# A change to a kernel

A Trainium2 kernel in Tile for eight cores. Each change is traced through the code before it is run; then its result is given, and at the end why.

## The inputs

From the reference program:

~~~python
D_MODEL = 1024
BATCH = 1
SEQ = 256
DEPTH = 2
N_A_LAYERS = DEPTH // 2
N_B_LAYERS = DEPTH - N_A_LAYERS
HG_HEADS = 8
HG_DK = D_MODEL // HG_HEADS
HG_DV = D_MODEL // HG_HEADS
HG_KEY = HG_HEADS * HG_DK
HG_VAL = HG_HEADS * HG_DV
HG_CHUNK = 64
ATT_HEADS = 8
ATT_HD = D_MODEL // ATT_HEADS
ATT_SCALE = ATT_HD ** -0.5
MOBA_BLOCK = 256
MOBA_TOPK = 3
Q_CHUNK = 16
NUM_BUCKETS = 32
MAX_DISTANCE = 1024
N_GROUPS = 4
EXPERTS_PER_GROUP = 8
N_EXPERTS = N_GROUPS * EXPERTS_PER_GROUP
EXPERT_TOPK = 2
EXPERT_FF = D_MODEL // 2
ROW_BLOCK = 128
EPS = 1e-6
kernel_name = 'hgrn2_moba_yoco_hmoe'
_drawn_inputs = setup_float32
def setup_float32(seed: int = 0) -> dict:
    key = jax.random.key(0)
    ks = jax.random.split(key, 24)
    def nrm(k, shape, scale):
        return jax.random.normal(k, shape, jnp.float32) * scale
    res = (2.0 * DEPTH) ** -0.5
    return {
        'x': nrm(ks[0], (BATCH, SEQ, D_MODEL), 1.0),
        'mix_norm': 1.0 + nrm(ks[1], (DEPTH, D_MODEL), 0.05),
        'ffn_norm': 1.0 + nrm(ks[2], (DEPTH, D_MODEL), 0.05),
        'hg_w_in': nrm(ks[3], (N_A_LAYERS, D_MODEL, 2 * HG_KEY + 2 * HG_VAL), D_MODEL ** -0.5),
        'hg_lb': nrm(ks[4], (N_A_LAYERS + 1, HG_KEY), 0.5),
        'hg_o_norm': 1.0 + nrm(ks[5], (N_A_LAYERS, HG_DV), 0.05),
        'hg_w_out': nrm(ks[6], (N_A_LAYERS, HG_VAL, D_MODEL), HG_VAL ** -0.5 * res),
        'kv_norm': 1.0 + nrm(ks[7], (D_MODEL,), 0.05),
        'w_kv': nrm(ks[8], (D_MODEL, 2 * ATT_HEADS * ATT_HD), D_MODEL ** -0.5),
        'k_norm': 1.0 + nrm(ks[9], (ATT_HD,), 0.05),
        'att_w_q': nrm(ks[10], (N_B_LAYERS, D_MODEL, ATT_HEADS * ATT_HD), D_MODEL ** -0.5),
        'q_norm': 1.0 + nrm(ks[11], (N_B_LAYERS, ATT_HD), 0.05),
        'att_w_o': nrm(ks[12], (N_B_LAYERS, ATT_HEADS * ATT_HD, D_MODEL), (ATT_HEADS * ATT_HD) ** -0.5 * res),
        'rel_bias': nrm(ks[13], (NUM_BUCKETS, ATT_HEADS), 0.5),
        'moe_w_group': nrm(ks[14], (DEPTH, D_MODEL, N_GROUPS), D_MODEL ** -0.5),
        'moe_b_group': nrm(ks[15], (DEPTH, N_GROUPS), 0.01),
        'moe_w_expert': nrm(ks[16], (DEPTH, D_MODEL, N_EXPERTS), D_MODEL ** -0.5),
        'moe_b_expert': nrm(ks[17], (DEPTH, N_EXPERTS), 0.01),
        'moe_w_in': nrm(ks[18], (DEPTH, N_EXPERTS, D_MODEL, 2 * EXPERT_FF), D_MODEL ** -0.5),
        'moe_w_out': nrm(ks[19], (DEPTH, N_EXPERTS, EXPERT_FF, D_MODEL), EXPERT_FF ** -0.5 * res),
    }
def setup_float32(seed=0):
    import zlib
    import numpy as np
    out = dict(_drawn_inputs(seed))
    spreads = {}
    factors = {'kv_norm': 4.582,
     'k_norm': 8.0,
     'q_norm': 5.829,
     'moe_b_group': 6.703,
     'moe_b_expert': 5.332}
    for name, (base, spread) in spreads.items():
        noise = np.random.default_rng([zlib.crc32(name.encode()), seed]).standard_normal(out[name].shape)
        drawn = base * np.exp(spread * noise) if base else spread * noise
        out[name] = __import__('jax').numpy.asarray(drawn.astype(out[name].dtype))
    for name, factor in factors.items():
        out[name] = (out[name] * factor).astype(out[name].dtype)
    return out
def setup_inputs():
    return {k: jnp.asarray(v).astype(jnp.bfloat16) for k, v in setup_float32(0).items()}
~~~

## The kernel

This version passes the check below.

~~~python
import numpy as np
import ml_dtypes
import concourse.bass as bass
from concourse import mybir
BF = mybir.dt.bfloat16
F32 = mybir.dt.float32
FR = mybir.dt.float32r
F16 = mybir.dt.float16
ALL = ("core_a", "core_b", "hbm")
RG = [list(range(8))]
AF = mybir.ActivationFunctionType
ALU = mybir.AluOpType
AX = mybir.AxisListType
EPS = 1e-6
FMIN = 0.004
BSTART = [0, 1, 2, 3, 4, 5, 6, 7, 8, 9, 10, 11, 12, 13, 14, 15, 16, 21, 27, 35, 46, 59, 77, 99, 128, 166, 216]
def input_shard_spec():
    return {
        "hg_lb": (None, ALL),
        "hg_w_out": (None, ALL, None),
        "att_w_q": (None, None, ALL),
        "att_w_o": (None, ALL, None),
        "rel_bias": (None, ALL),
        "moe_w_in": (None, ALL, None, None),
        "moe_w_out": (None, ALL, None, None),
    }
def _consts():
    p = np.arange(128)
    parts = {}
    parts["ident"] = np.eye(128)
    parts["anti"] = np.eye(128)[::-1]
    parts["ustrict"] = (p[:, None] < p[None, :]).astype(float)
    t = np.arange(256)
    m0 = (t[None, :] >= p[:, None]).astype(float)
    parts["cmask"] = m0
    i16 = np.arange(16)
    nm = np.where(i16[None, :] <= i16[:, None], 0.0, -30000.0).reshape(1, 256)
    parts["dmask"] = np.repeat(nm, 128, 0)
    parts["iota"] = np.repeat(np.arange(64)[None], 128, 0)
    parts["sel"] = (p[:, None] % 16 == np.arange(32)[None, :]).astype(float)
    off, pos = 0, {}
    for k, v in parts.items():
        pos[k] = (off, v.shape[1])
        off += v.shape[1]
    return np.concatenate(list(parts.values()), 1).astype(ml_dtypes.bfloat16), pos
def _bias_onehot():
    o = np.zeros((33, 384), np.float32)
    for i in range(384):
        d = 255 - i
        if d < 0:
            o[32, i] = -1e30
        else:
            b = max(k for k in range(27) if BSTART[k] <= d)
            o[b, i] = 1.0
    return o.astype(ml_dtypes.bfloat16)
def kernel(tc, ins, outs):
    nc = tc.nc
    V, S, G, T, SP = nc.vector, nc.scalar, nc.gpsimd, nc.tensor, nc.sync
    cnp, cpos = _consts()
    cdram = nc.inline_tensor(cnp, name="cst")
    ohdram = nc.inline_tensor(_bias_onehot(), name="boh")
    out = outs[0]
    pid = nc.sync.partition_id()
    from contextlib import ExitStack
    with ExitStack() as es:
        cp = es.enter_context(tc.sbuf_pool(name="cp", bufs=1))
        wp = es.enter_context(tc.sbuf_pool(name="wp", bufs=1))
        sb = es.enter_context(tc.sbuf_pool(name="sb", bufs=1))
        dr = es.enter_context(tc.tile_pool(name="dr", bufs=1, space=bass.MemoryType.DRAM))
        pp = es.enter_context(tc.psum_pool(name="pp", bufs=8))
        def psf(name):
            return pp.tile([128, 512], F32, name=name, tag="ps")
        def psb(name):
            return pp.tile([128, 1024], BF, name=name, tag="ps")
        def act6():
            i = mybir.InstLoadActFuncSet(name=nc.get_next_instruction_name(), act_func_set_id=6, engine=mybir.EngineType.Activation)
            return S.add_instruction(i)
        def after(x, y):
            tc.add_manual_dep(x.ins, y.ins.name, mybir.DependencyInfo(mybir.DependencyClass.Sync, mybir.DependencyReason.DATA), reason="order")
        ncst = cnp.shape[1]
        cst = cp.tile([128, ncst], BF, name="cst")
        xa = sb.tile([128, 2, 1024], BF, name="xa", tag="part")
        xsrc = ins["x"][0].rearrange("(a p) d -> p a d", a=2)
        SP.dma_start(out=xa[:, 0], in_=xsrc[:, 0])
        SP.dma_start(out=xa[:, 1], in_=xsrc[:, 1])
        SP.dma_start(out=cst[:, 0:128], in_=cdram[:, 0:128])
        nv = sb.tile([45, 128], BF, name="nv")
        SP.dma_start(out=nv[0:16], in_=ins["mix_norm"].rearrange("l (j p) -> (l j) p", p=128))
        SP.dma_start(out=nv[16:32], in_=ins["ffn_norm"].rearrange("l (j p) -> (l j) p", p=128))
        SP.dma_start(out=nv[32:40], in_=ins["kv_norm"].rearrange("(j p) -> j p", p=128))
        SP.dma_start(out=nv[40:42], in_=ins["hg_lb"][:, :])
        SP.dma_start(out=nv[42:43], in_=ins["hg_o_norm"][:, :])
        SP.dma_start(out=nv[43:44], in_=ins["q_norm"][:, :])
        SP.dma_start(out=nv[44:45], in_=ins["k_norm"].rearrange("(l c) -> l c", l=1))
        win = sb.tile([128, 8, 4, 128], BF, name="win", tag="win")
        wsrc = ins["hg_w_in"][0].rearrange("(j p) (s c) -> p j s c", j=8, s=4)
        for s_ in (1, 3, 0, 2):
            SP.dma_start(out=win[:, :, s_], in_=wsrc[:, :, s_, bass.ds(pid * 128, 128)])
        SP.dma_start(out=cst[:, 128:], in_=cdram[:, 128:])
        mset = {}
        for name, val in (("o1024", 1.0 / 1024), ("o128", 1.0 / 128), ("ones", 1.0)):
            mset[name] = cp.tile([128, 128], BF, name=name)
            G.memset(mset[name][:], val)
        def C(name, n=None):
            if name in mset:
                return mset[name][:, 0:n or 128]
            o, w = cpos[name]
            return cst[:, o:o + (n or w)]
        with nc.allow_non_contiguous_dma(reason="small vectors"):
            xo = sb.tile([32, 1024], BF, name="xo", tag="u2k")
            for a in range(2):
                SP.dma_start(out=xo[a * 16:(a + 1) * 16], in_=ins["x"][0, bass.ds(pid * 16 + a * 128, 16), :])
            wrb, rb = [], []
            for l in range(2):
                t = cp.tile([128, 8, 36], BF, name=f"wrb{l}")
                SP.dma_start(out=t[:, :, 0:4], in_=ins["moe_w_group"][l].rearrange("(j p) e -> p j e", j=8))
                SP.dma_start(out=t[:, :, 4:36], in_=ins["moe_w_expert"][l].rearrange("(j p) e -> p j e", j=8))
                wrb.append(t)
                t = cp.tile([32, 36], BF, name=f"rb{l}")
                SP.dma_start(out=t[:, 0:4], in_=ins["moe_b_group"][l:l + 1].to_broadcast([32, 4]))
                SP.dma_start(out=t[:, 4:36], in_=ins["moe_b_expert"][l:l + 1].to_broadcast([32, 32]))
                rb.append(t)
            relb = cp.tile([33, 1], BF, name="relb")
            G.memset(relb[:], 1.0)
            SP.dma_start(out=relb[0:32], in_=ins["rel_bias"][:, :])
            boh = cp.tile([33, 384], BF, name="boh")
            SP.dma_start(out=boh[:], in_=ohdram[:, :])
            vr = psf("vr")
            T.matmul(vr[0:1, 0:384], relb[:], boh[:], start=True, stop=True)
            vrow = sb.tile([1, 384], BF, name="vrow")
            V.tensor_copy(vrow[:], vr[0:1, 0:384])
            vd = dr.tile([1, 384], BF, name="vd")
            S.dma_start(out=vd[:], in_=vrow[:])
            H = cp.tile([128, 2, 256], BF, name="H")
            for a in range(2):
                vap = vd[0:1, 0:256]
                S.dma_start(out=H[:, a, 0:128 * (a + 1)], in_=bass.AP(vap.tensor, vap.offset + 128 - 128 * a, [[1, 128], [1, 128 * (a + 1)]]))
        wi, wo = {}, {}
        NSLOT = 16
        WINDOW = 4
        flight = []
        def stream(dst, src):
            d = SP.dma_start(out=dst, in_=src)
            if len(flight) >= WINDOW:
                tc.add_manual_dep(d.ins, flight[-WINDOW].ins.name,
                                  mybir.DependencyInfo(mybir.DependencyClass.Sync, mybir.DependencyReason.DATA),
                                  reason="bounded stream")
            flight.append(d)
        def wchunk(i, name):
            return wp.tile([128, 4, 1024], BF, name=name, tag=f"w{i % NSLOT}")
        def load_expert(l, e):
            i = (l * 4 + e) * 3
            src = ins["moe_w_in"][l, e].rearrange("(j p) f -> p j f", j=8)
            halves = []
            for c in range(2):
                t = wchunk(i + c, f"wi{l}{e}{c}")
                for h in range(4):
                    stream(t[:, h], src[:, 4 * c + h])
                halves.append(t)
            b = wchunk(i + 2, f"wo{l}{e}")
            src = ins["moe_w_out"][l, e].rearrange("(f p) d -> p f d", p=128)
            for h in range(4):
                stream(b[:, h], src[:, h])
            wi[l, e], wo[l, e] = halves, b
        who = cp.tile([128, 1024], BF, name="who")
        stream(who[:], ins["hg_w_out"][0])
        wao = cp.tile([128, 1024], BF, name="wao")
        for e in range(4):
            load_expert(0, e)
        ld6 = act6()
        nvp = psb("nvp")
        T.transpose(nvp[:, 0:45], nv[:], C("ident", 45)[0:45])
        nvT = cp.tile([128, 45], F32, name="nvT")
        V.tensor_copy(nvT[:], nvp[:, 0:45])
        ffn = [nvT[:, 16 + 8 * l:24 + 8 * l] for l in range(2)]
        mxn, kvn = nvT[:, 8:16], nvT[:, 32:40]
        lbd = cp.tile([128, 4], F32, name="lbd")
        V.tensor_tensor(lbd[:, 0:1], nvT[:, 41:42], nvT[:, 40:41], ALU.subtract)
        S.activation(lbd[:, 1:2], lbd[:, 0:1], AF.Exp)
        lbr = cp.tile([128, 4], F32, name="lbr")
        V.tensor_scalar(lbd[:, 2:3], lbd[:, 1:2], 1.0, None, ALU.add)
        V.reciprocal(lbr[:, 3:4], lbd[:, 2:3])
        V.tensor_scalar(lbr[:, 0:1], lbr[:, 3:4], FMIN, None, ALU.max)
        V.tensor_scalar(lbr[:, 1:2], lbr[:, 3:4], -1.0, 1.0, ALU.mult, ALU.add)
        vec = nvT[:, 42:45]
        G.tensor_scalar(nvT[:, 43:44], nvT[:, 43:44], float(128.0 ** -0.5), None, ALU.mult)
        wr = []
        for l in range(2):
            t = cp.tile([128, 8, 36], F32, name=f"wr{l}")
            G.tensor_tensor(t[:], wrb[l][:], ffn[l].unsqueeze(2).to_broadcast([128, 8, 36]), ALU.mult)
            wr.append(t)
        onesf = cp.tile([128, 1], F32, name="onesf")
        G.memset(onesf[:], 1.0)
        epst = cp.tile([128, 1], F32, name="epst")
        G.memset(epst[:], EPS)
        def rsqrt(dst, src, tmp, scale=1.0):
            S.activation(tmp, src, AF.Ln, bias=epst[0:tmp.shape[0]], scale=scale)
            S.activation(dst, tmp, AF.Exp, scale=-0.5)
        ss = sb.tile([128, 2], F32, name="ss")
        junk = sb.tile([128, 1024], BF, name="junk", tag="hrow")
        hT0 = sb.tile([128, 8, 256], F16, name="hT0", tag="b4c")
        idh = cp.tile([128, 128], F16, name="idh")
        G.tensor_copy(idh[:], C("ident"))
        for a in range(2):
            S.activation(junk[:], xa[:, a], AF.Square, accum_out=ss[:, a:a + 1])
        rs0 = sb.tile([128, 2], F32, name="rs0")
        xn = sb.tile([128, 2, 1024], F16, name="xn", tag="b4b")
        rr = sb.tile([128, 2], F32, name="rr")
        for a in range(2):
            rsqrt(rr[:, a:a + 1], ss[:, a:a + 1], rs0[:, a:a + 1], 1.0 / 1024)
            V.tensor_scalar(xn[:, a], xa[:, a], rr[:, a:a + 1], None, ALU.mult)
            pt = pp.tile([128, 1024], F16, name=f"xt{a}", tag="ps")
            ptv = pt[:].rearrange("p (j t) -> p j t", j=8)
            for j in range(8):
                T.transpose(ptv[:, j], xn[:, a, j * 128:(j + 1) * 128], idh[:])
            V.tensor_tensor(hT0[:, :, a * 128:(a + 1) * 128], ptv, nvT[:, 0:8].unsqueeze(2).to_broadcast([128, 8, 128]), ALU.mult)
        fg = psf("fg")
        qv = psf("qv")
        for dst, s_ in ((fg[:, 0:256], 1), (fg[:, 256:512], 3), (qv[:, 0:256], 0)):
            for j in range(8):
                T.matmul(dst, win[:, j, s_], hT0[:, j], start=j == 0, stop=j == 7)
        for a in range(2):
            for j in range(8):
                T.matmul(qv[:, 256 + a * 128:384 + a * 128], hT0[:, j, a * 128:(a + 1) * 128], win[:, j, 2], start=j == 0, stop=j == 7)
        xres = cp.tile([128, 8, 32], F32, name="xres0", tag="xr0")
        pt = psb("xot")
        ptv = pt[:, 0:256].rearrange("p (j t) -> p j t", j=8)
        for j in range(8):
            T.transpose(ptv[:, j], xo[:, j * 128:(j + 1) * 128], C("ident", 32)[0:32])
        V.tensor_copy(xres[:], ptv)
        kD = sb.tile([128, 16, 256], FR, name="kD", tag="win")
        G.memset(kD[:, 0:4, 64:128].bitcast(F32), 0.0)
        G.memset(kD[:, 8:12, 192:256].bitcast(F32), 0.0)
        ef = sb.tile([128, 2, 256], F32, name="ef", tag="e2k")
        u = sb.tile([128, 2, 256], F32, name="u", tag="u2k")
        lf = sb.tile([128, 256], F32, name="lf", tag="t1a")
        kk = sb.tile([128, 256], F32, name="kk", tag="t1b")
        fgv = fg[:].rearrange("p (s t) -> p s t", s=2)
        for i in range(2):
            S.activation(ef[:, i], fgv[:, i], AF.Exp, scale=-1.0)
            V.tensor_scalar(ef[:, i], ef[:, i], 1e30, None, ALU.min)
            S.activation(u[:, i], ef[:, i], AF.Ln, bias=1.0)
            if i == 0:
                S.activation(lf[:], ef[:, 0], AF.Ln, bias=1.0, scale=lbr[:, 0:1])
                V.tensor_tensor(lf[:], lf[:], u[:, 0], ALU.subtract)
            S.activation(u[:, i], u[:, i], AF.Exp, scale=-1.0)
        V.tensor_scalar(kk[:], u[:, 0], -1.0, 1.0, ALU.mult, ALU.add)
        V.tensor_scalar(kk[:], kk[:], lbr[:, 1:2], None, ALU.mult)
        bb = sb.tile([128, 16, 16], F32, name="bb")
        V.tensor_tensor_scan(bb[:].rearrange("p i r -> p (i r)"), onesf[:].to_broadcast([128, 256]), lf[:], 0.0, ALU.mult, ALU.add)
        bl = sb.tile([128, 16, 16], F32, name="bl", tag="t1a")
        V.tensor_tensor(bl[:], bb[:], bb[:, :, 7:8].to_broadcast([128, 16, 16]), ALU.subtract)
        pv = sb.tile([128, 16], F32, name="pv")
        G.tensor_copy(pv[:], bb[:, :, 7])
        dd = sb.tile([128, 16, 16], F32, name="dd", tag="dd")
        G.tensor_tensor(dd[:], pv[:].unsqueeze(2).to_broadcast([128, 16, 16]), pv[:].unsqueeze(1).to_broadcast([128, 16, 16]), ALU.subtract)
        G.tensor_tensor(dd[:], dd[:], C("dmask").rearrange("p (i r) -> p i r", i=16), ALU.add)
        eqk = sb.tile([128, 2, 256], F32, name="eqk", tag="e2k")
        D = sb.tile([128, 16, 16], F32, name="D", tag="D")
        blf = bl[:].rearrange("p i r -> p (i r)")
        S.activation(eqk[:, 0], blf, AF.Exp, scale=-1.0)
        S.activation(eqk[:, 1], blf, AF.Exp)
        S.activation(D[:], dd[:], AF.Exp)
        V.tensor_tensor(kk[:], kk[:], eqk[:, 0], ALU.mult)
        kl = kk[:].rearrange("p (i r) -> p i r", r=16)
        qs = sb.tile([128, 256], FR, name="qs", tag="xo")
        V.scalar_tensor_tensor(qs[:], qv[:, 0:256], float(128.0 ** -0.5), eqk[:, 1], ALU.mult, ALU.mult)
        vv = sb.tile([128, 256], FR, name="vv", tag="vv")
        S.copy(vv[:], qv[:, 256:512])
        gon = sb.tile([128, 256], F32, name="gon", tag="gon")
        V.scalar_tensor_tensor(gon[:], fg[:, 256:512], vec[:, 0:1], u[:, 1], ALU.mult, ALU.mult)
        kDv = kD[:].rearrange("p i (j r) -> p i j r", r=16)
        for g, eng in ((0, V), (1, G), (2, G), (3, V)):
            nJ = 4 * (g + 1)
            eng.tensor_tensor(
                kDv[:, 4 * g:4 * g + 4, 0:nJ],
                kl[:, 0:nJ].unsqueeze(1).to_broadcast([128, 4, nJ, 16]),
                D[:, 4 * g:4 * g + 4, 0:nJ].unsqueeze(3).to_broadcast([128, 4, nJ, 16]),
                ALU.mult)
        sc = psf("sc")
        for I in range(16):
            T.matmul(sc[:, 16 * I:16 * I + 16], kD[:, I, 0:128], qs[:, 16 * I:16 * I + 16], start=True, stop=True)
            if I >= 8:
                T.matmul(sc[:, 128 + 16 * I:144 + 16 * I], kD[:, I, 128:256], qs[:, 16 * I:16 * I + 16], start=True, stop=True)
        sT = sb.tile([128, 384], FR, name="sT")
        V.tensor_tensor(sT[:, 0:256], sc[:, 0:256], C("cmask"), ALU.mult)
        V.tensor_tensor(sT[:, 256:384], sc[:, 256:384], C("cmask", 128), ALU.mult)
        oT = psf("oT")
        T.matmul(oT[:, 0:256], vv[:, 0:128], sT[:, 0:256], start=True, stop=False)
        T.matmul(oT[:, 128:256], vv[:, 128:256], sT[:, 256:384], start=False, stop=True)
        osq = sb.tile([128, 256], BF, name="osq", tag="osq")
        S.activation(osq[:], oT[:, 0:256], AF.Square)
        om = psf("om")
        T.matmul(om[:, 0:256], C("o128"), osq[:], start=True, stop=True)
        orr = sb.tile([128, 256], F32, name="orr", tag="t1a")
        rsqrt(orr[:], om[:, 0:256], orr[:])
        ogf = sb.tile([128, 256], F32, name="ogf", tag="t1b")
        V.tensor_tensor(ogf[:], oT[:, 0:256], gon[:], ALU.mult)
        og = sb.tile([128, 256], F16, name="og", tag="og")
        V.tensor_tensor(og[:], ogf[:], orr[:], ALU.mult)
        def project_out(ogT, w, part):
            for a in range(2):
                for h in range(2):
                    ps = psf(f"po{a}{h}")
                    T.matmul(ps[:], ogT[:, a * 128:(a + 1) * 128], w[:, h * 512:(h + 1) * 512], start=True, stop=True)
                    if h == 0:
                        S.copy(part[:, a, 0:512], ps[:])
                    else:
                        V.tensor_copy(part[:, a, 512:1024], ps[:])
        def a2a_sum(part, xold, tag):
            rcv = sb.tile([128, 2, 1024], F16, name=f"rcv{tag}", tag="b4b")
            with tc.collective(replica_groups=RG, shared_outs=[rcv[:]], sems=1) as cc:
                (recv,) = cc.sems
                inc = cc.remote_dma_broadcast_einops(rcv[:], part[:], remote_sem=recv, rearrange="R (S q) a c -> S (R q) a c")
                cc.wait_inc(recv, inc, acquire=[rcv[:]])
            ps = psf(f"as{tag}")
            psv = ps[:, 0:256].rearrange("p (j t) -> p j t", j=8)
            for j in range(8):
                for a in range(2):
                    T.matmul(psv[:, j, a * 16:(a + 1) * 16], rcv[:, a, j * 128:(j + 1) * 128], C("sel", 16), start=True, stop=True)
            xnew = cp.tile([128, 8, 32], F32, name=f"xres{tag}", tag="xr" + ("0" if tag[0] == "m" else "1"))
            V.tensor_tensor(xnew[:], xold[:], psv, ALU.add)
            return xnew
        def rstd_T(x, tag):
            sq = sb.tile([128, 256], BF, name=f"sq{tag}", tag="sq")
            S.activation(sq[:], x[:].rearrange("p j t -> p (j t)"), AF.Square)
            ps = psf(f"ms{tag}")
            for j in range(8):
                T.matmul(ps[:, 0:32], C("o1024"), sq[:, j * 32:(j + 1) * 32], start=j == 0, stop=j == 7)
            r = sb.tile([128, 32], F32, name=f"rs{tag}", tag="rst")
            rsqrt(r[:], ps[:, 0:32], r[:])
            return r[:].unsqueeze(1).to_broadcast([128, 8, 32])
        def moe(l, x):
            r = rstd_T(x, f"m{l}")
            xnf = sb.tile([128, 8, 32], F32, name=f"xnf{l}", tag="xnf")
            V.tensor_tensor(xnf[:], x[:], r, ALU.mult)
            lg = psf(f"lg{l}")
            for j in range(8):
                T.matmul(lg[0:32, 0:36], xnf[:, j], wr[l][:, j], start=j == 0, stop=j == 7)
            hT = sb.tile([128, 8, 32], BF, name=f"hT{l}", tag="hTb")
            V.tensor_tensor(hT[:], xnf[:], ffn[l].unsqueeze(2).to_broadcast([128, 8, 32]), ALU.mult)
            pt = psb(f"ht{l}")
            for j in range(8):
                T.transpose(pt[0:32, j * 128:(j + 1) * 128], hT[:, j], C("ident"))
            hrow = sb.tile([32, 1024], BF, name=f"hrow{l}", tag="hrow")
            S.copy(hrow[:, 0:512], pt[0:32, 0:512])
            V.tensor_copy(hrow[:, 512:1024], pt[0:32, 512:1024])
            hall = sb.tile([128, 2, 1024], BF, name=f"hall{l}", tag="b4a")
            with tc.collective(replica_groups=RG, shared_outs=[hall[:]], sems=1) as cc:
                (recv,) = cc.sems
                inc = cc.remote_dma_broadcast_einops(hall[:], hrow[:], remote_sem=recv, repeat="R (a q) c -> S (R q) a c", sizes={"a": 2})
                cc.wait_inc(recv, inc, acquire=[hall[:]])
            lgs = sb.tile([32, 36], F32, name=f"lgs{l}", tag="lgs")
            V.tensor_tensor(lgs[:], lg[0:32, 0:36], rb[l][:], ALU.add)
            gm = sb.tile([32, 8], F32, name=f"gm{l}", tag="gm")
            V.tensor_reduce(gm[:, 0:1], lgs[:, 0:4], axis=AX.X, op=ALU.max)
            geq = sb.tile([32, 4], F32, name=f"geq{l}", tag="geq")
            V.tensor_scalar(geq[:], lgs[:, 0:4], gm[:, 0:1], 1e30, ALU.is_lt, ALU.mult)
            em = sb.tile([32, 4, 8], F32, name=f"em{l}", tag="em")
            V.tensor_tensor(em[:], lgs[:, 4:36].rearrange("t (g e) -> t g e", g=4), geq[:].unsqueeze(2).to_broadcast([32, 4, 8]), ALU.subtract)
            emf = em[:].rearrange("t g e -> t (g e)")
            m8 = sb.tile([32, 8], F32, name=f"m8{l}", tag="m8")
            V.max(m8[:], emf)
            ng = sb.tile([32, 4], F32, name=f"ng{l}", tag="ng")
            V.tensor_scalar(ng[:, 0:1], gm[:, 0:1], -1.0, None, ALU.mult)
            V.tensor_scalar(ng[:, 1:2], m8[:, 0:1], -1.0, None, ALU.mult)
            eg = sb.tile([32, 4], F32, name=f"eg{l}", tag="eg")
            gs = sb.tile([32, 4], F32, name=f"gs{l}", tag="gs")
            S.activation(eg[:], lgs[:, 0:4], AF.Exp, bias=ng[:, 0:1], accum_out=gs[:, 0:1])
            e2 = sb.tile([32, 2], F32, name=f"e2{l}", tag="e2")
            S.activation(e2[:, 0:1], m8[:, 1:2], AF.Exp, bias=ng[:, 1:2])
            ee = sb.tile([32, 32], F32, name=f"ee{l}", tag="ee")
            S.activation(ee[:], emf, AF.Exp, bias=ng[:, 1:2])
            S.activation(e2[:, 1:2], ee[:, 0:1], AF.Silu)
            V.scalar_tensor_tensor(gs[:, 1:2], e2[:, 0:1], 1.0, gs[:, 0:1], ALU.add, ALU.mult)
            V.reciprocal(gs[:, 2:3], gs[:, 1:2])
            sel = sb.tile([32, 32], F32, name=f"sel{l}", tag="selw")
            V.tensor_scalar(sel[:], emf, m8[:, 1:2], gs[:, 2:3], ALU.is_ge, ALU.mult)
            wd = sb.tile([32, 32], F32, name=f"wd{l}", tag="wd")
            V.tensor_tensor(wd[:], sel[:], ee[:], ALU.mult)
            W4 = sb.tile([128, 2, 4], F32, name=f"W4{l}", tag="W4")
            with tc.collective(replica_groups=RG, shared_outs=[W4[:]], sems=1) as cc:
                (recv,) = cc.sems
                inc = cc.remote_dma_broadcast_einops(W4[:], wd[:], remote_sem=recv, rearrange="R (a q) (S e) -> S (R q) a e", sizes={"a": 2})
                cc.wait_inc(recv, inc, acquire=[W4[:]])
            W4f = W4[:].rearrange("p a e -> p (a e)")
            M = sb.tile([128, 8], BF, name=f"M{l}", tag="M")
            V.tensor_scalar(M[:], W4f, 0.0, None, ALU.is_gt)
            pos = psf(f"pos{l}")
            T.matmul(pos[:, 0:8], C("ustrict"), M[:], start=True, stop=False)
            T.matmul(pos[:, 4:8], C("ones"), M[:, 0:4], start=False, stop=True)
            posm = sb.tile([128, 8], F32, name=f"posm{l}", tag="posm")
            V.tensor_scalar(posm[:], W4f, 0.0, 1000.0, ALU.is_le, ALU.mult)
            V.tensor_tensor(posm[:], posm[:], pos[:, 0:8], ALU.add)
            Sm = sb.tile([128, 8, 64], BF, name=f"Sm{l}", tag="Sm")
            V.tensor_tensor(Sm[:], C("iota").unsqueeze(1).to_broadcast([128, 8, 64]), posm[:].unsqueeze(2).to_broadcast([128, 8, 64]), ALU.is_equal)
            Sw = sb.tile([128, 8, 64], BF, name=f"Sw{l}", tag="Sw")
            G.tensor_tensor(Sw[:], Sm[:], W4f.unsqueeze(2).to_broadcast([128, 8, 64]), ALU.mult)
            xe = sb.tile([128, 8, 256], BF, name=f"xe{l}", tag="b4b")
            for jj in range(4):
                ps = psf(f"xd{l}{jj}")
                for k in range(2):
                    j = 2 * jj + k
                    for a in range(2):
                        T.matmul(ps[:, k * 256:(k + 1) * 256], hall[:, a, j * 128:(j + 1) * 128],
                                 Sm[:, a * 4:(a + 1) * 4].rearrange("p e s -> p (e s)"), start=a == 0, stop=a == 1)
                dst = xe[:, 2 * jj:2 * jj + 2].rearrange("p k s -> p (k s)")
                if jj % 2 == 0:
                    S.copy(dst, ps[:])
                else:
                    V.tensor_copy(dst, ps[:])
            ptw = psb(f"swt{l}")
            for a in range(2):
                for pr in range(2):
                    T.transpose(ptw[:, pr * 256 + a * 128:pr * 256 + (a + 1) * 128],
                                Sw[:, a * 4 + pr * 2:a * 4 + pr * 2 + 2].rearrange("p e s -> p (e s)"), C("ident"))
            SwT = sb.tile([128, 2, 256], BF, name=f"SwT{l}", tag="SwT")
            S.copy(SwT[:].rearrange("p a b -> p (a b)"), ptw[:, 0:512])
            ys = sb.tile([128, 2, 1024], BF, name=f"ys{l}", tag="b4c")
            acts = []
            for e in range(4):
                hu = psf(f"hu{l}{e}")
                for fb in range(8):
                    for j in range(8):
                        T.matmul(hu[:, fb * 64:(fb + 1) * 64], wi[l, e][j // 4][:, j % 4, fb * 128:(fb + 1) * 128],
                                 xe[:, j, e * 64:(e + 1) * 64], start=j == 0, stop=j == 7)
                th = sb.tile([128, 256], F32, name=f"th{l}{e}", tag=("t1a", "t1b")[e % 2])
                si = S.activation(th[:], hu[:, 0:256], AF.Silu)
                if e == 3 and l == 0:
                    ld = act6()
                    after(ld, si)
                ac = sb.tile([128, 4, 64], BF, name=f"ac{l}{e}", tag=f"ac{e}")
                V.tensor_tensor(ac[:].rearrange("p f s -> p (f s)"), th[:], hu[:, 256:512], ALU.mult)
                acts.append(ac)
                if e % 2 == 1:
                    pr = e // 2
                    for h in range(2):
                        py = psf(f"y{l}{pr}{h}")
                        for fb in range(4):
                            for k in range(2):
                                T.matmul(py[k * 64:(k + 1) * 64, :], acts[pr * 2 + k][:, fb], wo[l, pr * 2 + k][:, fb, h * 512:(h + 1) * 512],
                                         start=fb == 0, stop=fb == 3)
                        dst = ys[:, pr, h * 512:(h + 1) * 512]
                        src = py[:]
                        if h == 0:
                            S.copy(dst, src)
                        else:
                            V.tensor_copy(dst, src)
            part = sb.tile([128, 2, 1024], F16, name=f"pm{l}", tag="part")
            for a in range(2):
                for h in range(2):
                    ps = psf(f"cb{l}{a}{h}")
                    for pr in range(2):
                        T.matmul(ps[:], SwT[:, pr, a * 128:(a + 1) * 128], ys[:, pr, h * 512:(h + 1) * 512], start=pr == 0, stop=pr == 1)
                    if h == 0:
                        S.copy(part[:, a, 0:512], ps[:])
                    else:
                        V.tensor_copy(part[:, a, 512:1024], ps[:])
            return a2a_sum(part, x, f"m{l}")
        part = sb.tile([128, 2, 1024], F16, name="ph", tag="part")
        project_out(og, who, part)
        xres = a2a_sum(part, xres, "h")
        wkv = cp.tile([128, 8, 2, 128], F16, name="wkvh")
        wq = cp.tile([128, 8, 128], F16, name="wqh")
        wraw = sb.tile([128, 8, 3, 128], BF, name="wraw", tag="win")
        ksrc = ins["w_kv"].rearrange("(j p) (s c) -> p j s c", j=8, s=2)
        stream(wraw[:, :, 0], ins["att_w_q"][0].rearrange("(j p) c -> p j c", j=8))
        for s_ in range(2):
            stream(wraw[:, :, 1 + s_], ksrc[:, :, s_, bass.ds(pid * 128, 128)])
        stream(wao[:], ins["att_w_o"][0])
        for e in range(4):
            load_expert(1, e)
        xres = moe(0, xres)
        G.tensor_tensor(wkv[:].rearrange("p j s c -> p j (s c)"), wraw[:, :, 1:3].rearrange("p j s c -> p j (s c)"), kvn.unsqueeze(2).to_broadcast([128, 8, 256]), ALU.mult)
        G.tensor_tensor(wq[:], wraw[:, :, 0], mxn.unsqueeze(2).to_broadcast([128, 8, 128]), ALU.mult)
        r = rstd_T(xres, "a")
        xnT = sb.tile([128, 8, 32], F16, name="xnT")
        V.tensor_tensor(xnT[:], xres[:], r, ALU.mult)
        xall = sb.tile([128, 8, 256], F16, name="xall", tag="b4a")
        with tc.collective(replica_groups=RG, shared_outs=[xall[:]], sems=1) as cc:
            (recv,) = cc.sems
            inc = cc.remote_dma_broadcast_einops(xall[:], xnT[:].rearrange("p j t -> p (j t)"), remote_sem=recv, repeat="R p f -> S p R f")
            cc.wait_inc(recv, inc, acquire=[xall[:]])
        xv = xall[:].rearrange("p r (j a q) -> p j a r q", j=8, a=2)
        qk = psf("qk")
        for i, w in ((0, wq[:]), (1, wkv[:, :, 0])):
            for j in range(8):
                T.matmul(qk[:, i * 256:(i + 1) * 256], w[:, j], xv[:, j], start=j == 0, stop=j == 7)
        va = psf("va")
        for j in range(8):
            T.matmul(va[:, 0:256], wkv[:, j, 1], xv[:, j], start=j == 0, stop=j == 7)
        qsq = sb.tile([128, 512], BF, name="qsq", tag="t1a")
        S.activation(qsq[:], qk[:], AF.Square)
        qm = psf("qm")
        T.matmul(qm[:], C("o128"), qsq[:], start=True, stop=True)
        qr = sb.tile([128, 512], F32, name="qr", tag="e2k")
        rsqrt(qr[:], qm[:], qr[:])
        qn = sb.tile([128, 2, 256], F16, name="qn", tag="D")
        for i in range(2):
            V.scalar_tensor_tensor(qn[:, i], qk[:, i * 256:(i + 1) * 256], vec[:, 1 + i:2 + i], qr[:, i * 256:(i + 1) * 256], ALU.mult, ALU.mult)
        vb = sb.tile([128, 256], BF, name="vb", tag="osq")
        vT = sb.tile([128, 256], BF, name="vT", tag="vv")
        S.copy(vT[:], va[:, 0:256])
        vtp = psb("vtp")
        for a in range(2):
            T.transpose(vtp[:, a * 128:(a + 1) * 128], vT[:, a * 128:(a + 1) * 128], C("ident"))
        S.copy(vb[:], vtp[:, 0:256])
        nmx = sb.tile([128, 2], F32, name="nmx")
        den = sb.tile([128, 2], F32, name="den")
        rden = sb.tile([128, 2], F32, name="rden")
        P = sb.tile([128, 2, 256], BF, name="P", tag="dd")
        ppt = psb("ppt")
        for a in range(2):
            st = psf(f"st{a}")
            nk = 128 * (a + 1)
            T.matmul(st[:, 0:nk], C("anti"), H[:, a, 0:nk], start=True, stop=False)
            T.matmul(st[:, 0:nk], qn[:, 0, a * 128:(a + 1) * 128], qn[:, 1, 0:nk], start=False, stop=True)
            V.tensor_reduce(nmx[:, a:a + 1], st[:, 0:nk], axis=AX.X, op=ALU.max, negate=True)
            S.activation(P[:, a, 0:nk], st[:, 0:nk], AF.Exp, bias=nmx[:, a:a + 1], accum_out=den[:, a:a + 1])
            V.reciprocal(rden[:, a:a + 1], den[:, a:a + 1])
            V.tensor_scalar(P[:, a, 0:nk], P[:, a, 0:nk], rden[:, a:a + 1], None, ALU.mult)
            for k in range(a + 1):
                T.transpose(ppt[:, (a + k) * 128:(a + k + 1) * 128], P[:, a, k * 128:(k + 1) * 128], C("ident"))
        PT = sb.tile([128, 384], BF, name="PT", tag="gon")
        V.tensor_copy(PT[:], ppt[:, 0:384])
        oa = psf("oa")
        T.matmul(oa[:, 0:256], vb[:, 0:128], PT[:, 0:256], start=True, stop=False)
        T.matmul(oa[:, 128:256], vb[:, 128:256], PT[:, 256:384], start=False, stop=True)
        oab = sb.tile([128, 256], F16, name="oab", tag="og")
        V.tensor_copy(oab[:], oa[:, 0:256])
        part = sb.tile([128, 2, 1024], F16, name="pa", tag="part")
        project_out(oab, wao, part)
        xres = a2a_sum(part, xres, "a")
        xres = moe(1, xres)
        xb = sb.tile([128, 8, 32], BF, name="xb")
        V.tensor_copy(xb[:], xres[:])
        pt = psb("fo")
        for j in range(8):
            T.transpose(pt[0:32, j * 128:(j + 1) * 128], xb[:, j], C("ident"))
        fin = sb.tile([32, 1024], BF, name="fin", tag="hrow")
        S.copy(fin[:, 0:512], pt[0:32, 0:512])
        V.tensor_copy(fin[:, 512:1024], pt[0:32, 512:1024])
        fall = sb.tile([128, 2, 1024], BF, name="fall", tag="b4a")
        with tc.collective(replica_groups=RG, shared_outs=[fall[:]], sems=1) as cc:
            (recv,) = cc.sems
            inc = cc.remote_dma_broadcast_einops(fall[:], fin[:], remote_sem=recv, repeat="R (a q) c -> S (R q) a c", sizes={"a": 2})
            cc.wait_inc(recv, inc, acquire=[fall[:]])
        SP.dma_start(out=out[0].rearrange("(a p) d -> p a d", a=2), in_=fall[:])
~~~

## The check

Each version is built for the chip and then run in the instruction-level simulator with its race detector on. The run must end, and the outputs must be finite and agree with the reference within bounds. A version can fail by a data race, a semaphore race, a deadlock, NaN or inf, wrong values, a read of memory that it has not written, or a refusal by the build. The simulator fills memory that was never written with NaN and refuses most reads of bytes that still belong to an earlier tile. Tile gives a tile its slot at its first write; tiles of one tag take their slots in the order in which the code first writes them, while other ready work may be reordered; a deadlock over slots is found when the kernel is built. The race detector takes semaphore waits and drains, with what follows from them, as order. Queue order serves between TensorE's matmuls and transposes, except in the row-tile case below; on another engine it does not order a compute instruction's write after an earlier compute instruction's read, whatever the distance. It also counts as data races, when nothing orders them, two engines on one PSUM bank and 32-partition quadrant, reads included; two matmuls from different row tiles of one tiling mode into one bank and quadrant; and two Pool instructions in which different Q7 cores both read or both write the same 16 partitions, the cores being counted from each operand's start partition. A wait on an engine's compute instruction covers its earlier compute instructions. Most reads of SBUF or PSUM bytes last written under another tensor's name are refused, padding included.

## Change 1, to the kernel above

~~~diff
--- before.py
+++ after.py
@@ -125,16 +125,6 @@
             SP.dma_start(out=relb[0:32], in_=ins["rel_bias"][:, :])
             boh = cp.tile([33, 384], BF, name="boh")
             SP.dma_start(out=boh[:], in_=ohdram[:, :])
-            vr = psf("vr")
-            T.matmul(vr[0:1, 0:384], relb[:], boh[:], start=True, stop=True)
-            vrow = sb.tile([1, 384], BF, name="vrow")
-            V.tensor_copy(vrow[:], vr[0:1, 0:384])
-            vd = dr.tile([1, 384], BF, name="vd")
-            S.dma_start(out=vd[:], in_=vrow[:])
-            H = cp.tile([128, 2, 256], BF, name="H")
-            for a in range(2):
-                vap = vd[0:1, 0:256]
-                S.dma_start(out=H[:, a, 0:128 * (a + 1)], in_=bass.AP(vap.tensor, vap.offset + 128 - 128 * a, [[1, 128], [1, 128 * (a + 1)]]))
         wi, wo = {}, {}
         NSLOT = 16
         WINDOW = 4
@@ -191,6 +181,8 @@
             wr.append(t)
         onesf = cp.tile([128, 1], F32, name="onesf")
         G.memset(onesf[:], 1.0)
+        idf = cp.tile([128, 128], F32, name="idf")
+        G.tensor_copy(idf[:], C("ident"))
         epst = cp.tile([128, 1], F32, name="epst")
         G.memset(epst[:], EPS)
         def rsqrt(dst, src, tmp, scale=1.0):
@@ -277,6 +269,16 @@
                 kl[:, 0:nJ].unsqueeze(1).to_broadcast([128, 4, nJ, 16]),
                 D[:, 4 * g:4 * g + 4, 0:nJ].unsqueeze(3).to_broadcast([128, 4, nJ, 16]),
                 ALU.mult)
+        vr = psf("vr")
+        T.matmul(vr[0:1, 0:384], relb[:], boh[:], start=True, stop=True)
+        vrow = sb.tile([1, 384], BF, name="vrow")
+        V.tensor_copy(vrow[:], vr[0:1, 0:384])
+        vd = dr.tile([1, 384], BF, name="vd")
+        S.dma_start(out=vd[:], in_=vrow[:])
+        H = cp.tile([128, 2, 256], BF, name="H")
+        for a in range(2):
+            vap = vd[0:1, 0:256]
+            S.dma_start(out=H[:, a, 0:128 * (a + 1)], in_=bass.AP(vap.tensor, vap.offset + 128 - 128 * a, [[1, 128], [1, 128 * (a + 1)]]))
         sc = psf("sc")
         for I in range(16):
             T.matmul(sc[:, 16 * I:16 * I + 16], kD[:, I, 0:128], qs[:, 16 * I:16 * I + 16], start=True, stop=True)
@@ -307,12 +309,15 @@
                         S.copy(part[:, a, 0:512], ps[:])
                     else:
                         V.tensor_copy(part[:, a, 512:1024], ps[:])
-        def a2a_sum(part, xold, tag):
+        def a2a_rows(part, tag):
             rcv = sb.tile([128, 2, 1024], F16, name=f"rcv{tag}", tag="b4b")
-            with tc.collective(replica_groups=RG, shared_outs=[rcv[:]], sems=1) as cc:
+            with tc.collective(replica_groups=RG, shared_outs=[rcv[:]], sems=1, stream="s") as cc:
                 (recv,) = cc.sems
                 inc = cc.remote_dma_broadcast_einops(rcv[:], part[:], remote_sem=recv, rearrange="R (S q) a c -> S (R q) a c")
                 cc.wait_inc(recv, inc, acquire=[rcv[:]])
+            return rcv
+        def a2a_sum(part, xold, tag):
+            rcv = a2a_rows(part, tag)
             ps = psf(f"as{tag}")
             psv = ps[:, 0:256].rearrange("p (j t) -> p j t", j=8)
             for j in range(8):
@@ -346,7 +351,7 @@
             S.copy(hrow[:, 0:512], pt[0:32, 0:512])
             V.tensor_copy(hrow[:, 512:1024], pt[0:32, 512:1024])
             hall = sb.tile([128, 2, 1024], BF, name=f"hall{l}", tag="b4a")
-            with tc.collective(replica_groups=RG, shared_outs=[hall[:]], sems=1) as cc:
+            with tc.collective(replica_groups=RG, shared_outs=[hall[:]], sems=1, stream="h") as cc:
                 (recv,) = cc.sems
                 inc = cc.remote_dma_broadcast_einops(hall[:], hrow[:], remote_sem=recv, repeat="R (a q) c -> S (R q) a c", sizes={"a": 2})
                 cc.wait_inc(recv, inc, acquire=[hall[:]])
@@ -379,7 +384,7 @@
             wd = sb.tile([32, 32], F32, name=f"wd{l}", tag="wd")
             V.tensor_tensor(wd[:], sel[:], ee[:], ALU.mult)
             W4 = sb.tile([128, 2, 4], F32, name=f"W4{l}", tag="W4")
-            with tc.collective(replica_groups=RG, shared_outs=[W4[:]], sems=1) as cc:
+            with tc.collective(replica_groups=RG, shared_outs=[W4[:]], sems=1, stream="w") as cc:
                 (recv,) = cc.sems
                 inc = cc.remote_dma_broadcast_einops(W4[:], wd[:], remote_sem=recv, rearrange="R (a q) (S e) -> S (R q) a e", sizes={"a": 2})
                 cc.wait_inc(recv, inc, acquire=[W4[:]])
@@ -456,7 +461,7 @@
                         S.copy(part[:, a, 0:512], ps[:])
                     else:
                         V.tensor_copy(part[:, a, 512:1024], ps[:])
-            return a2a_sum(part, x, f"m{l}")
+            return part
         part = sb.tile([128, 2, 1024], F16, name="ph", tag="part")
         project_out(og, who, part)
         xres = a2a_sum(part, xres, "h")
@@ -470,14 +475,14 @@
         stream(wao[:], ins["att_w_o"][0])
         for e in range(4):
             load_expert(1, e)
-        xres = moe(0, xres)
+        xres = a2a_sum(moe(0, xres), xres, "m0")
         G.tensor_tensor(wkv[:].rearrange("p j s c -> p j (s c)"), wraw[:, :, 1:3].rearrange("p j s c -> p j (s c)"), kvn.unsqueeze(2).to_broadcast([128, 8, 256]), ALU.mult)
         G.tensor_tensor(wq[:], wraw[:, :, 0], mxn.unsqueeze(2).to_broadcast([128, 8, 128]), ALU.mult)
         r = rstd_T(xres, "a")
         xnT = sb.tile([128, 8, 32], F16, name="xnT")
         V.tensor_tensor(xnT[:], xres[:], r, ALU.mult)
         xall = sb.tile([128, 8, 256], F16, name="xall", tag="b4a")
-        with tc.collective(replica_groups=RG, shared_outs=[xall[:]], sems=1) as cc:
+        with tc.collective(replica_groups=RG, shared_outs=[xall[:]], sems=1, stream="x") as cc:
             (recv,) = cc.sems
             inc = cc.remote_dma_broadcast_einops(xall[:], xnT[:].rearrange("p j t -> p (j t)"), remote_sem=recv, repeat="R p f -> S p R f")
             cc.wait_inc(recv, inc, acquire=[xall[:]])
@@ -531,18 +536,28 @@
         part = sb.tile([128, 2, 1024], F16, name="pa", tag="part")
         project_out(oab, wao, part)
         xres = a2a_sum(part, xres, "a")
-        xres = moe(1, xres)
-        xb = sb.tile([128, 8, 32], BF, name="xb")
-        V.tensor_copy(xb[:], xres[:])
-        pt = psb("fo")
-        for j in range(8):
-            T.transpose(pt[0:32, j * 128:(j + 1) * 128], xb[:, j], C("ident"))
-        fin = sb.tile([32, 1024], BF, name="fin", tag="hrow")
-        S.copy(fin[:, 0:512], pt[0:32, 0:512])
-        V.tensor_copy(fin[:, 512:1024], pt[0:32, 512:1024])
+        part = moe(1, xres)
+        fps = [psf(f"fo{h}") for h in range(2)]
+        for h in range(2):
+            for a in range(2):
+                for j in range(4):
+                    T.matmul(fps[h][a * 32:a * 32 + 16, j * 128:(j + 1) * 128], xres[:, 4 * h + j, a * 16:(a + 1) * 16], idf[:],
+                             start=j == 0, stop=False)
+        rcv = a2a_rows(part, "m1")
+        fin = sb.tile([64, 1024], BF, name="fin", tag="hrow")
+        for h in range(2):
+            for a in range(2):
+                T.matmul(fps[h][a * 32:(a + 1) * 32, :], C("sel"), rcv[:, a, h * 512:(h + 1) * 512], start=False, stop=True)
+            if h == 0:
+                S.copy(fin[:, 0:512], fps[h][0:64, :])
+            else:
+                V.tensor_copy(fin[:, 512:1024], fps[h][0:64, :])
         fall = sb.tile([128, 2, 1024], BF, name="fall", tag="b4a")
-        with tc.collective(replica_groups=RG, shared_outs=[fall[:]], sems=1) as cc:
-            (recv,) = cc.sems
-            inc = cc.remote_dma_broadcast_einops(fall[:], fin[:], remote_sem=recv, repeat="R (a q) c -> S (R q) a c", sizes={"a": 2})
-            cc.wait_inc(recv, inc, acquire=[fall[:]])
-        SP.dma_start(out=out[0].rearrange("(a p) d -> p a d", a=2), in_=fall[:])
+        with tc.collective(replica_groups=RG, shared_outs=[fall[:]], sems=2, stream="f") as cc:
+            for a in range(2):
+                cc.remote_dma_broadcast_einops(fall[:, a], fin[a * 32:a * 32 + 16], remote_sem=cc.sems[a], repeat="R q c -> S (R q) c")
+            for a in range(2):
+                cc.wait_inc(cc.sems[a], 16, acquire=[fall[:, a]])
+        osrc = out[0].rearrange("(a p) d -> p a d", a=2)
+        for a in range(2):
+            SP.dma_start(out=osrc[:, a], in_=fall[:, a])
~~~

### Trace

1. Hunks in the diff's order.
 - The `vr`/`vrow`/`vd`/`H` block moves from the load section to just before `sc`. It touches one "ps" slot, DRAM `vd`, and `H`.
 - `idf` is new: [128,128] F32 in `cp`, written by `G.tensor_copy(idf[:], C("ident"))`.
 - `a2a_rows` is split out of `a2a_sum`, and its collective gets `stream="s"`.
 - `hall`, `W4` and `xall` get streams "h", "w" and "x".
 - `moe` returns `part`, and its first caller wraps it in `a2a_sum`.
 - The tail loses `xb`, the transposes and the last `a2a_sum`. Two banks `fps[h]` take the residual and the received sum, and `fin` grows to 64 rows.
 - `fall` uses two semaphores, the literal 16, and two stores.

2. Moved block. Does anything read `H` before its new place? The only reader is `T.matmul(st[:, 0:nk], C("anti"), H[:, a, 0:nk], ...)`, far below. The widest DRAM index is at a=0: 128 + 127 + 127 = 382, below 384. For a=1 it is 0 + 127 + 255 = 382. `H[:, 0, 128:256]` stays unwritten, but the reader takes only `0:128` for a=0. `vr[0:1, 0:384]` is written by one matmul with `start=True` and read over the same range. `relb` and `boh` are loaded above. The block closes.

3. Space. `idf` adds 512 bytes per partition. The removed `xb` [128,8,32] BF gives back 512 bytes. `fin` is still 2048 bytes per partition under tag "hrow", where `junk` already has 128 partitions. The net is zero.

4. `idf` legality. Pool reads SBUF `cst[:, 0:128]` and writes SBUF, with no PSUM operand. The neighbouring Pool instructions span partitions from 0, so core k serves the same 16 partitions in each. As the moving operand of an F32 matmul against F32 `xres`, it has the same dtype pairing as `xnf` with `wr`.

5. `moe` returning `part`. Does the residual survive? `a2a_sum(moe(0, xres), xres, "m0")` evaluates with the old `xres` ("xr1") and writes "xr0". `xres` "a" then takes "xr1", and its readers in the tail are `moe(1, xres)` and the `fps` matmuls. No later tile of tag "xr1" is created, so nothing overwrites it.

6. Streams. Can two collectives with different names overlap wrongly? Each still has its own `shared_outs`, semaphore and `acquire`. How the builder maps a stream name is not in the printed lines, and the Trainium skill does not say. No fault can be shown from them.

7. The literal 16. The passing code waits on the returned `inc`; the new lines discard it and use `cc.wait_inc(cc.sems[a], 16, acquire=[fall[:, a]])`. Is 16 the whole count? Eight senders each write one block of `fall[:, a]`, so 16 means two increments per sender. That fits sixteen DMA engines shared over eight destinations, but the function's body is left out. The value stays unproved. Each half has its own semaphore, so one half's arrivals cannot fill the other's count.

8. `fall` coverage. For a=0 the source is `fin[0:16]`, for a=1 `fin[32:48]`. `S (R q) c` gives 8 × 16 = 128 partitions for each `fall[:, a]`. Row R*16+q of half a matches the input `pid * 16 + a * 128`. Each store reads only its own half. Shapes agree.

9. The residual matmuls, h=0.
 - a=0, j=0: output `fps[0][0:16, 0:128]`, `start=True`. The stationary operand `xres[:, 0, 0:16]` has M=16, and the moving `idf` has N=128. Bits of the bank in quadrant 0 are cleared, then those of columns 0–127 are set.
 - j=1: columns 128–255, `start=False`; the bits are clear, so it overwrites. j=3 fills 384–511 likewise.
 - a=1: output `[32:48]`, quadrant 1; its j=0 clear does not touch quadrant 0.
 - h=1 repeats this in the other bank. The last trip is columns 384–511 of partitions 32–47.
 Values are right for rows 0–15 and 32–47.

10. What is in rows 16–31 and 48–63? None of these sixteen matmuls writes them. The Trainium skill's PSUM page states that a written quadrant's bits are set on all 32 partitions of the written columns, while data on the inactive partitions is untouched, and that a later matmul without `first_mm` there adds onto stale data. After step 9, every column of quadrants 0 and 1 therefore has its bit set, with rows 16–31 and 48–63 holding whatever the slot's earlier user left.

11. The sum matmuls: `T.matmul(fps[h][a * 32:(a + 1) * 32, :], C("sel"), rcv[:, a, ...], start=False, stop=True)`. `C("sel")` is the full [128,32]. Column m is one where p % 16 == m, so columns 16–31 are all zero. Rows 0–15 receive residual plus sum. Rows 16–31 receive stale + 0, because the bit is set.

12. Do those bytes belong to an earlier tile? "ps" has eight slots, and many tiles with 128 written partitions came before `fo0` and `fo1`: `y1...`, `cb1...`, `hu1...`. The bytes at rows 16–31 and 48–63 were last written under such a name. Adding in place needs their old value, which is a read of another tile's bytes. The zero columns make the addend zero, but do not turn the addition into an overwrite.

13. Would a different bit rule save it? If bits were set only on named partitions, step 9's clear would leave rows 16–31 clear and the sum matmul would write zeros. The skill's measurement for trn2 contradicts that. Whether the simulator keeps bits per element is not in the printed lines, so this is the main doubt.

14. Could the stale rows become wrong output? `S.copy(fin[:, 0:512], fps[h][0:64, :])` reads them into `fin` rows 16–31 and 48–63. Only `fin[0:16]` and `fin[32:48]` are sent. Wrong values in the output are therefore excluded; the fault can only be the read itself.

15. Remaining places. ScalarE reads bank `fo0` and VectorE bank `fo1`, so there is no shared bank. All `fps` matmuls use K=128, one row tile. Two held banks of eight leave six, and `a2a_rows` needs none, so no slot cycle appears.

16. Weighing. The moved block, tags, space and coverage close. The count of 16 and the stream names rest on lines left out, with no contradiction found. The certain point under the trn2 bit rule is the accumulation in rows 16–31 and 48–63 of `fps`, on every schedule, onto bytes of an earlier PSUM tile. The forecast is a refused read of another tile's data at the first `C("sel")` matmul of the tail. That read would not arise if the simulator sets bits only on the partitions named.

Verdict before the run: it reads memory that it has not written, or goes out of bounds (chance of passing: 42 in 100).

### Result

The version read memory that it had not written, or went out of bounds.

~~~text
concourse.bass_interp.WorkerFailure: Worker process crashed during simulation: 1 (exit code 1), 2 (exit code 1), 3 (exit code 1), 4 (exit code 1), 6 (exit code 1), 7 (exit code 1)
Worker 1 raised RuntimeError: Attempt to read data for psum tensor fo0_1599 (id: 73) accessed memory that's potentially conflicting with
- hu12_1424 (line 72, id: 65)
(The other workers' errors are in this exception's `raised`, and on stderr.)
~~~

## Trying a fix

Steps 10 to 12 found it: `fo0` is `fps[0]`, and the earlier owner `hu12`, with its line 72 and id 65, wrote the stale rows 16–31 and 48–63. A repair must give those rows defined values before `start=False`; zeroing both banks keeps the early residual.

~~~diff
--- before.py
+++ after.py
@@ -540,4 +540,6 @@
         fps = [psf(f"fo{h}") for h in range(2)]
         for h in range(2):
+            V.memset(fps[h][0:64, :], 0.0)
+        for h in range(2):
             for a in range(2):
                 for j in range(4):
~~~

After the memset all 64 rows used belong to `fo0` or `fo1`, and the idle rows hold zero. The sum then gives zero there whether the bits are set or clear. The residual still overwrites its named rows. No bytes or slots are added, and Tile orders VectorE before TensorE on each bank. The count of 16 agrees with eight pushes of 2. A hidden fault in the split broadcast or named streams remains the main risk. Chance of passing: 82 in 100.

The patched version stopped with an error in the simulator.

~~~text
concourse.bass_interp.WorkerFailure: Worker process crashed during simulation: 1 (exit code 1), 2 (exit code 1), 3 (exit code 1), 4 (exit code 1), 5 (exit code 1), 6 (exit code 1), 7 (exit code 1), 8 (exit code 1)
Worker 1 raised RuntimeError: I-1625: start=False matmul into fo0_1599 outside an open accumulation group in that PSUM bank (none started, already stopped, or the data belongs to another group): missing start=True?
(The other workers' errors are in this exception's `raised`, and on stderr.)
~~~

### A second try, on top of the first

The first try's patch fell short: the read of `hu12` bytes is gone, and an accumulation fault at the same rows shows. Worker 1 names I-1625, a `start=False` matmul into `fo0_1599`; the matmul is likely the first `C("sel")` one. The residual group writes only 16 rows per half, 0–15 and 32–47. The sum names 32 rows, so rows 16–31 and 48–63 were never in the open group: VectorE wrote their zeros, and such a write opens none. The change's `(a + 1) * 32` with the full `C("sel")` sets this off. The repair must add over exactly the residual's rows, using `C("sel", 16)`. The memset stays, so that the 64-row copies read zeros in the idle rows. The paired `py` groups already stop separately on different partitions of one bank.

~~~diff
--- before.py
+++ after.py
@@ -550,5 +550,5 @@
         for h in range(2):
             for a in range(2):
-                T.matmul(fps[h][a * 32:(a + 1) * 32, :], C("sel"), rcv[:, a, h * 512:(h + 1) * 512], start=False, stop=True)
+                T.matmul(fps[h][a * 32:a * 32 + 16, :], C("sel", 16), rcv[:, a, h * 512:(h + 1) * 512], start=False, stop=True)
             if h == 0:
                 S.copy(fin[:, 0:512], fps[h][0:64, :])
~~~

Each sum now touches only rows and columns that its residual group wrote, so it adds the received rows inside an open group. The idle rows keep zeros written under the same tile name, and both copies may read 64 rows. No count or space changes. What remains is the simulator's view of a group whose later columns began with `start=False`, and the broadcasts behind it, which no run has reached yet. Chance of passing: 80 in 100.

The patched version passed the check.

The pass confirms that the narrowed sum together with the memset closes both refusals; it was not run on a chip. The memset alone was the first try, and it was refused; the narrowed sum was not run without the memset. The patch cures the fault: nothing adds into the idle rows. It keeps the early residual, but places a VectorE write before it. "A repair must give those rows defined values" and "must add over exactly the residual's rows" are too strong: narrowing the sum and both copies, or widening the residual with zeros, are alternatives in the code.

## Why change 1 failed

The deciding rule is from the Trainium skill's PSUM page: on trn2 `has_written` is one bit per 32-partition quadrant and fp32 column, set even for partitions that a matmul leaves unwritten. Before the change, the received sum had a PSUM tile of its own, written over all 128 partitions with `start=True`, and the residual was added by VectorE.

The second refusal has another rule: a VectorE write neither sets nor clears the bits and opens no group, and the simulator's check on the open group refuses a `start=False` matmul that would add to data outside the open group.

On a chip those rows get stale plus zero, as columns 16–31 of `sel` are zero, and only `fin[0:16]` and `fin[32:48]` are sent, so by the code the output is unharmed (not run).

The trace in hindsight. The cause found is the real one; steps 10 to 12 decided it. Step 13's doubt is likely settled: the first refusal was of a read, which fits bits set for the whole quadrant, since with clear bits the `sel` matmul would have overwritten. The second refusal shows a further check, on the open group, which the trace did not weigh. So step 14's "the fault can only be the read itself" was too narrow, although the output values are unharmed as it says. Step 7 rested on a left-out body and a guess about engines; the settled fact is that each of 8 senders adds 2, so 16 is the full count. Step 6, on streams, rested on left-out lines; the patched version keeps them and passes.

To carry over. When a matmul that opens an accumulation in PSUM covers fewer partitions of a 32-partition quadrant than a later `start=False` matmul, check who wrote the remaining rows: on trn2 their bits are already set in the columns that the group has written, so the later matmul adds to old data there instead of overwriting. Zeroing them from VectorE makes the sum right by the skill's rules, but in this kernel the simulator still refused the later matmul, since the rows were outside the open group. Letting both matmuls cover the same rows avoids both refusals at the matmul; a later read of the rows left out still needs them written under the tile's own name.
